# A change to a kernel

A Trainium2 kernel in raw Bass. Each change is traced through the code before it is run; then its result is given, and at the end why.

## The inputs

From the reference program:

~~~python
D_MODEL = 1024
BATCH = 1
SEQ = 256
DEPTH = 2
CONV_WIDTH = D_MODEL // 2
CONV_GROUPS = 8
CONV_KERNEL = 31
N_HEADS = 8
HEAD_DIM = 64
N_KV_HEADS = 2
GQA = N_HEADS // N_KV_HEADS
ATTN_WIDTH = N_HEADS * HEAD_DIM
KV_WIDTH = N_KV_HEADS * HEAD_DIM
MIX_WIDTH = CONV_WIDTH + ATTN_WIDTH
N_BRANCH = 3
IN_WIDTH = 2 * CONV_WIDTH + ATTN_WIDTH + 6 * KV_WIDTH + N_HEADS * N_BRANCH
CMP_BLOCK = 32
CMP_STRIDE = 16
CMP_HIDDEN = 256
SEL_BLOCK = 64
SEL_TOPK = 8
WINDOW = 512
Q_BLOCK = 128
FORCE_BONUS = 1e4
NEG_INF = -1e30
D_FF = 2816
N_EXPERTS = 8
TOP_K = 2
D_FF_EXPERT = 3584
N_DENSE = (DEPTH + 1) // 2
N_MOE = DEPTH // 2
EPS = 1e-6
kernel_name = "hymba_conformer_nsa_moe_block"
_drawn_inputs = setup_inputs
def setup_inputs(seed: int = 0) -> dict:
    key = jax.random.key(seed)
    ks = jax.random.split(key, 32)
    def nrm(k, shape, scale):
        return jax.random.normal(k, shape, jnp.float32) * scale
    L, Dh = DEPTH, HEAD_DIM
    return {
        "x": nrm(ks[0], (BATCH, SEQ, D_MODEL), 1.0),
        "attn_norm_g": 1.0 + nrm(ks[1], (L, D_MODEL), 0.02),
        "w_in": nrm(ks[2], (L, D_MODEL, IN_WIDTH), D_MODEL ** -0.5),
        "conv_dw_w": nrm(ks[3], (L, CONV_KERNEL, CONV_WIDTH), CONV_KERNEL ** -0.5),
        "conv_dw_b": nrm(ks[4], (L, CONV_WIDTH), 0.02),
        "conv_ln_g": 1.0 + nrm(ks[5], (L, CONV_WIDTH), 0.02),
        "conv_ln_b": nrm(ks[6], (L, CONV_WIDTH), 0.02),
        "q_norm_g": 1.0 + nrm(ks[7], (L, Dh), 0.02),
        "k_norm_g": 1.0 + nrm(ks[8], (L, N_BRANCH, Dh), 0.02),
        "cmp_pos_k": nrm(ks[9], (L, CMP_BLOCK, Dh), 0.1),
        "cmp_pos_v": nrm(ks[10], (L, CMP_BLOCK, Dh), 0.1),
        "cmp_k_w1": nrm(ks[11], (L, CMP_BLOCK * Dh, CMP_HIDDEN), (CMP_BLOCK * Dh) ** -0.5),
        "cmp_k_b1": nrm(ks[12], (L, CMP_HIDDEN), 0.02),
        "cmp_k_w2": nrm(ks[13], (L, CMP_HIDDEN, Dh), CMP_HIDDEN ** -0.5),
        "cmp_k_b2": nrm(ks[14], (L, Dh), 0.02),
        "cmp_v_w1": nrm(ks[15], (L, CMP_BLOCK * Dh, CMP_HIDDEN), (CMP_BLOCK * Dh) ** -0.5),
        "cmp_v_b1": nrm(ks[16], (L, CMP_HIDDEN), 0.02),
        "cmp_v_w2": nrm(ks[17], (L, CMP_HIDDEN, Dh), CMP_HIDDEN ** -0.5),
        "cmp_v_b2": nrm(ks[18], (L, Dh), 0.02),
        "w_out": nrm(ks[19], (L, MIX_WIDTH, D_MODEL), MIX_WIDTH ** -0.5),
        "ffn_norm_g": 1.0 + nrm(ks[20], (L, D_MODEL), 0.02),
        "dense_w1": nrm(ks[21], (N_DENSE, D_MODEL, D_FF), D_MODEL ** -0.5),
        "dense_w3": nrm(ks[22], (N_DENSE, D_MODEL, D_FF), D_MODEL ** -0.5),
        "dense_w2": nrm(ks[23], (N_DENSE, D_FF, D_MODEL), D_FF ** -0.5),
        "router_w": nrm(ks[24], (N_MOE, D_MODEL, N_EXPERTS), D_MODEL ** -0.5),
        "moe_w1": nrm(ks[25], (N_MOE, N_EXPERTS, D_MODEL, D_FF_EXPERT), D_MODEL ** -0.5),
        "moe_w3": nrm(ks[26], (N_MOE, N_EXPERTS, D_MODEL, D_FF_EXPERT), D_MODEL ** -0.5),
        "moe_w2": nrm(ks[27], (N_MOE, N_EXPERTS, D_FF_EXPERT, D_MODEL), D_FF_EXPERT ** -0.5),
    }
def setup_inputs(seed=0):
    import zlib
    import numpy as np
    out = dict(_drawn_inputs(seed))
    spreads = {}
    factors = {'q_norm_g': 2.689,
     'k_norm_g': 4.149,
     'cmp_pos_k': 3.113,
     'cmp_k_b1': 8.0,
     'cmp_k_b2': 6.557,
     'cmp_v_b1': 2.822,
     'cmp_v_b2': 3.737}
    for name, (base, spread) in spreads.items():
        noise = np.random.default_rng([zlib.crc32(name.encode()), seed]).standard_normal(out[name].shape)
        drawn = base * np.exp(spread * noise) if base else spread * noise
        out[name] = __import__('jax').numpy.asarray(drawn.astype(out[name].dtype))
    for name, factor in factors.items():
        out[name] = (out[name] * factor).astype(out[name].dtype)
    return out
~~~

## The kernel

This version passes the check below. Parts that the changes do not touch are left out, as marked.

~~~python
from contextlib import ExitStack
import concourse.bass as bass
from concourse import mybir
P = 128
BANK = 512
ALU = mybir.AluOpType
ACT = mybir.ActivationFunctionType
F32 = mybir.dt.float32
F32R = mybir.dt.float32r
I32 = mybir.dt.int32
AX_X = mybir.AxisListType.X
NEG = -1e30
EPS = 1e-6
def hymba_trunk(nc, x, w_in, cmp_k_w1, cmp_v_w1, w_out, dense_w1, dense_w3, dense_w2,
                moe_w1, moe_w3, moe_w2, small, rows, router, out):
    S, D = x.shape
    L = w_in.shape[0]
    CONV = w_out.shape[1] // 2
    HD, KV, G = 64, 2, 4
    H = KV * G
    TAPS = 31
    CMP_BLOCK, CMP_STRIDE = 32, 16
    NCMP = (S - CMP_BLOCK) // CMP_STRIDE + 1
    CPAD = 32
    MC = CPAD + NCMP
    HID = cmp_k_w1.shape[2]
    FD = dense_w1.shape[1]
    E, FE = moe_w1.shape[0], moe_w1.shape[2]
    NT = S // P
    KD = D // P
    NH = D // BANK
    CC = CONV // P
    LP = CMP_BLOCK * HD // P
    ZA = w_in.shape[2] - 2 * CONV
    AW = H * HD
    KC0, VC0, KS0, VS0, KW0, VW0, GL0 = [AW + i * KV * HD for i in range(7)]
    PAD = TAPS - 1
    CAP = P
    PASSES = S // CAP
    FCH = FE // BANK
    FB = BANK // P
    PAIR = 2
# ... lines 43 to 49 left out
    NSM = at
    assert small.shape[2] == NSM
    SLOTS, SLOT, PIECE, RAW, SPLIT = 4, 8 * BANK, 4 * BANK, 7, 3
    DG = 2 * P
    NDG = FD // DG
# ... lines 55 to 67 left out
    piece_of = {key: n for n, key in enumerate(pieces)}
    BASE = len(pieces)
# ... lines 70 to 73 left out
    XS = len(expert_stream)
# ... lines 75 to 77 left out
    with ctx:
        def sb(name, shape, dt=F32):
            return ctx.enter_context(nc.sbuf_tensor(name, shape, dt))
        def sem(name):
            return ctx.enter_context(nc.semaphore(name))
# ... lines 83 to 91 left out
        ident = sb("ident", [P, P])
        before = sb("before", [P, P])
# ... lines 94 to 124 left out
        ARENA = 11944
        mixT = attention_phase.enter_context(nc.sbuf_tensor("mixT", [P, KD, S], F32))
        arena = attention_phase.enter_context(nc.sbuf_tensor("arena", [P, ARENA], F32))
        def carve(sizes):
            at, got = 0, []
            for n in sizes:
                got.append(arena[:, at:at + n])
                at += n
            assert at <= ARENA, at
            return got
# ... lines 135 to 146 left out
        hidT = pt_[:, 1536:1536 + 4 * CPAD * 2].rearrange("p (a n) -> p a n", a=4)
        blkT = pt_[:, 2048:2048 + 2 * LP * 2 * CPAD].rearrange("p (a l m) -> p a l m", a=2, l=LP)
        hn_flat = hn[:].rearrange("p i d -> p (i d)")
        qn = hn_flat[:, 0:NT * AW].rearrange("p (i g k d) -> p i g k d", i=NT, g=G, k=KV)
        kn = hn_flat[:, NT * AW:NT * AW + NT * 2 * P].rearrange("p (i b k d) -> p i b k d", i=NT, b=2, k=KV)
        scores = hn_flat[:, 0:2 * BANK].rearrange("p (a n) -> p a n", a=2)
        probs = hn_flat[:, 2 * BANK:4 * BANK].rearrange("p (a n) -> p a n", a=2)
        cpT = sq_[:, 0:NT * BANK].rearrange("p (i n) -> p i n", i=NT)
        attention_phase.close()
        def sb_d(name, shape, dt=F32):
            return dense_phase.enter_context(nc.sbuf_tensor(name, shape, dt))
        hT_hi, hT_lo = sb_d("hT_hi", [P, KD, S], F32R), sb_d("hT_lo", [P, KD, S], F32R)
        dact_hi, dact_lo = sb_d("dact_hi", [P, 2, S], F32R), sb_d("dact_lo", [P, 2, S], F32R)
        dsg, dact = sb_d("dsg", [P, 2, 2 * S]), sb_d("dact", [P, 2, 2 * S])
        dense_phase.close()
        def sb_e(name, shape, dt=F32):
            return expert_phase.enter_context(nc.sbuf_tensor(name, shape, dt))
        h_hi, h_lo = sb_e("h_hi", [P, NT, D], F32R), sb_e("h_lo", [P, NT, D], F32R)
        xe_hi = sb_e("xe_hi", [P, KD, PAIR * CAP], F32R)
        xe_lo = sb_e("xe_lo", [P, KD, PAIR * CAP], F32R)
        actT_hi, actT_lo = sb_e("actT_hi", [P, 2, BANK], F32R), sb_e("actT_lo", [P, 2, BANK], F32R)
        ye_hi, ye_lo = sb_e("ye_hi", [P, D], F32R), sb_e("ye_lo", [P, D], F32R)
        sel = sb_e("sel", [P, NT, PAIR * CAP], F32R)
        selT = sb_e("selT", [P, S], F32R)
        slot_weight = sb_e("slot_weight", [P, 1])
# ... lines 172 to 174 left out
        bank = [ctx.enter_context(nc.psum_tensor(f"bank{b}", [P, BANK], F32)) for b in range(8)]
# ... lines 176 to 202 left out
        wo_psum, x_ready = sem("wo_psum"), sem("x_ready")
        w_hi_ready, w_lo_ready, w_used = sem("w_hi_ready"), sem("w_lo_ready"), sem("w_used")
# ... lines 205 to 215 left out
        xe_psum, xe_ready = sem("xe_psum"), sem("xe_ready")
# ... lines 217 to 219 left out
        def slot(n):
            return ring[:, (n % SLOTS) * SLOT:(n % SLOTS + 1) * SLOT]
        def raw(t):
            return ring[:, (t % RAW) * PIECE:(t % RAW + 1) * PIECE]
# ... lines 224 to 236 left out
        def view(kind, l, c):
            _, k, n = source(kind, l, c)
            return slot(slot_of[kind, l, c])[:, 0:k * n].rearrange("p (k n) -> p k n", k=k)
        def split_views(t, k):
            return [w[t % SPLIT][:].rearrange("p (k n) -> p k n", k=k) for w in (w_hi, w_lo)]
        def last_read(key):
            kind, l, c = key
            if kind[0] == "d":
                return w_lo_ready, piece_of[key] + 1
            return {"win": (glu_psum, CC * (l + 1)) if c < 2 else (z_psum, 6 * l + 2 * (c - 1)),
                    "cmp": (hid_psum, 2 * l + c + 1),
                    "wout": (wo_psum, 2 * NT * l + NH * (NT - 1) + c + 1)}[kind]
        def wait_slot(eng, kind, l, c):
            n = slot_of[kind, l, c]
            eng.wait_ge(slot_arrived[n % SLOTS], 16 * (n // SLOTS + 1))
        def nth(j, each, n):
            if j is None:
                return n
            pair, h = j
            return pair * (PAIR * each) + (h * each + n)
        def wait_raw(eng, t, j=None):
            eng.wait_ge(piece_arrived[t % RAW], nth(j, 16 * XS // RAW, 16 * (t // RAW + 1)))
# ... lines 259 to 264 left out
        NU = len(units)
        group_last = [max(n for n, un in enumerate(units) if un[0] == gi) for gi in range(len(groups))]
        def exp_count(l, n):
            return l * sum(un[5] for un in units) + sum(un[5] for un in units[:n + 1])
        BACK = (3, 5, 6, 7)
        QB = KD // 2
        XE_BANK = (1, 3, 7, 0, 2, 1, 3, 7)
        XE_AFTER = {5: 1, 6: 2, 7: 3}
        block = ctx.enter_context(nc.Block())
        @block.sync
        def _(sp):
            for i in range(NT):
                sp.dma_start(x_sb[:, i, :], x[i * P:(i + 1) * P, :]).then_inc(x_loaded, 16)
            tenant = {}
            for key in stream:
                if key in slot_of:
                    n = slot_of[key]
                    parts, dst, arrived = (2 * (n % SLOTS), 2 * (n % SLOTS) + 1), slot(n), slot_arrived[n % SLOTS]
                else:
                    t = piece_of[key]
                    parts, dst, arrived = (t % RAW,), raw(t), piece_arrived[t % RAW]
                for before_it in dict.fromkeys(tenant[q] for q in parts if q in tenant):
                    sp.wait_ge(*last_read(before_it))
                tenant.update({q: key for q in parts})
                src, k, m = source(*key)
                sp.dma_start(dst[:, 0:k * m].rearrange("p (k n) -> p k n", k=k), src).then_inc(arrived, 16)
            def stream_expert(j, e, first):
                w1 = moe_w1[e].rearrange("(k p) n -> p k n", p=P)
                w3 = moe_w3[e].rearrange("(k p) n -> p k n", p=P)
                w2 = moe_w2[e].rearrange("(k p) n -> p k n", p=P)
                for m, (kind, c, half) in enumerate(expert_stream):
                    t = BASE + m
                    if first and m < RAW:
                        for before_it in dict.fromkeys([tenant[t % RAW]]):
                            sp.wait_ge(*last_read(before_it))
                    else:
                        sp.wait_ge(w_lo_ready, j * XS + (t - RAW + 1))
                    if kind == "e2":
                        src = w2[:, c * FB + 2 * half:c * FB + 2 * half + 2, :]
                        dst = raw(t).rearrange("p (k n) -> p k n", k=2)
                    else:
                        src = (w1 if kind == "e1" else w3)[:, 4 * half:4 * half + 4, c * BANK:(c + 1) * BANK]
                        dst = raw(t).rearrange("p (k n) -> p k n", k=4)
                    sp.dma_start(dst, src).then_inc(piece_arrived[t % RAW], 16)
            stream_expert(0, 0, True)
            with sp.Fori(1, E) as j:
                stream_expert(j, j, False)
            sp.wait_ge(trips_ready, 1)
            pairs = sp.value_load(trips_i[0:1, 0:1], min_val=E // PAIR, max_val=PASSES * E // PAIR)
            with sp.If(pairs > E // PAIR):
                with sp.Fori(E, PASSES * E) as j:
                    stream_expert(j, j - E, False)
            sp.wait_ge(trips_done, 1)
            for i in range(NT):
                sp.dma_start(out[i * P:(i + 1) * P, :], x_sb[:, i, :]).then_inc(stored, 16)
            sp.wait_ge(stored, 16 * NT)
        @block.gpsimd
        def _(pl):
            nc.gpsimd.memset(ident[:], 0.0).then_inc(const_step, 1)
            nc.gpsimd.memset(ones[:], 1.0).then_inc(const_step, 1)
            nc.gpsimd.memset(causal[:], 0.0).then_inc(const_step, 1)
            nc.gpsimd.memset(cmask[:], 1.0).then_inc(const_step, 1)
            nc.gpsimd.memset(cneg[:], 0.0).then_inc(const_step, 1)
            nc.gpsimd.memset(group_mean[:], 1.0 / HD).then_inc(const_step, 1)
            nc.gpsimd.memset(minus_half[:], -0.5).then_inc(const_step, 1)
            nc.gpsimd.memset(before[:], 1.0).then_inc(const_step, 1)
            nc.gpsimd.iota(iota_f[:], pattern=[[1, P]], base=0, channel_multiplier=0,
                           allow_small_or_imprecise_dtypes=True).then_inc(const_step, 1)
            nc.gpsimd.iota(eidx[:], pattern=[[0, NT], [1, E]], base=0, channel_multiplier=0,
                           allow_small_or_imprecise_dtypes=True).then_inc(const_step, 1)
            pl.wait_ge(const_step, 10)
            nc.gpsimd.affine_select(out=ident[:], in_=ident[:], compare_op=ALU.not_equal, fill=1.0, base=0,
                                    pattern=[[-1, P]], channel_multiplier=1).then_inc(const_ready, 1)
            nc.gpsimd.affine_select(out=causal[:, P:], in_=causal[:, P:], compare_op=ALU.is_ge, fill=NEG, base=0,
                                    pattern=[[-1, P]], channel_multiplier=1).then_inc(const_ready, 1)
            for m, fill in ((cmask, 0.0), (cneg, NEG)):
                nc.gpsimd.affine_select(out=m[:], in_=m[:], compare_op=ALU.is_ge, fill=fill,
                                        base=-(CMP_BLOCK - 1), pattern=[[P, NT], [-CMP_STRIDE, NCMP]],
                                        channel_multiplier=1).then_inc(const_ready, 1)
            nc.gpsimd.affine_select(out=before[:], in_=before[:], compare_op=ALU.is_ge, fill=0.0, base=-1,
                                    pattern=[[1, P]], channel_multiplier=-1).then_inc(const_ready, 1)
            for n, p0 in enumerate((0, HD)):
                pl.wait_ge(const_ready, 5 + n)
                blk = group_mean[p0:p0 + HD, HD - p0:2 * HD - p0]
                nc.gpsimd.memset(blk, 0.0).then_inc(const_ready, 1)
            pl.wait_ge(const_ready, 7)
            nc.gpsimd.memset(u[:, :, 0:PAD], 0.0).then_inc(pads_ready, 1)
            nc.gpsimd.memset(cp[:], 0.0).then_inc(pads_ready, 1)
            for l in range(L):
                for m in (2 * l, 2 * l + 1):
                    if m % 2 == 0:
                        for i in range(NT):
                            pl.wait_ge(ms_ready, NT * m + i + 1)
                            nc.gpsimd.tensor_tensor(rms[:, i:i + 1], ss[:, i:i + 1], minus_half[:, 0:1],
                                                    ALU.pow).then_inc(rms_ready, 1)
                        pl.wait_ge(stat_ready, l + 1)
                        nc.gpsimd.tensor_tensor(rstat[:], stat[:], minus_half[:], ALU.pow).then_inc(rstat_ready, 1)
                        pl.wait_ge(rstat_ready, l + 1)
                        pl.wait_ge(cstat_ready, l + 1)
                        nc.gpsimd.tensor_tensor(cstat[0:MC, 1:2], cstat[0:MC, 0:1], minus_half[0:MC, 0:1],
                                                ALU.pow).then_inc(rcstat_ready, 1)
                    else:
                        pl.wait_ge(rcstat_ready, l + 1)
                        pl.wait_ge(centred_ready, 2 * (l + 1))
                        nc.gpsimd.tensor_tensor(u[:, :, PAD:], y[:], y[:], ALU.mult).then_inc(squares_ready, 1)
                        pl.wait_ge(squares_ready, l + 1)
                        for i in range(NT):
                            pl.wait_ge(ms_ready, NT * m + i + 1)
                            nc.gpsimd.tensor_tensor(rms[:, i:i + 1], ss[:, i:i + 1], minus_half[:, 0:1],
                                                    ALU.pow).then_inc(rms_ready, 1)
        @block.scalar
        def _(sc):
# ... lines 377 to 379 left out
            def p_(l, name, i=0, n=1):
                return par[:, l, col[name] + i:col[name] + i + n]
            def square_sums(m):
                if m == 0:
                    sc.wait_ge(x_loaded, 16 * NT)
                for i in range(NT):
                    if m > 0:
                        sc.wait_ge(x_ready, 4 * (m - 1) + NH * (i + 1))
                    nc.scalar.activation(hn[:, i, :], x_sb[:, i, :], ACT.Square,
                                         accum_out=ss[:, i:i + 1]).then_inc(ss_ready, 1)
            def high_part(t, j=None):
                wait_raw(sc, t, j)
                if t >= SPLIT:
                    sc.wait_ge(w_used, nth(j, XS, t - SPLIT + 1))
                nc.scalar.copy(w_hi[t % SPLIT][:], raw(t)).then_inc(w_hi_ready, 1)
            for l in range(L):
                square_sums(2 * l)
# ... lines 397 to 403 left out
                for n in range(6):
                    c, i = divmod(n, NT)
                    w = min(BANK, ZA - c * BANK)
                    sc.wait_ge(z_psum, 6 * l + n + 1)
                    nc.scalar.copy(z[:, i, c * BANK:c * BANK + w], bank[2 + n][:, 0:w]).then_inc(z_ready, 1)
                sc.wait_ge(z_ready, 6 * l + 6)
                for i in range(NT):
# ... lines 411 to 418 left out
                sc.wait_ge(cmp_psum, 2 * l + 2)
                nc.scalar.copy(vc[0:MC, :], bank[6][0:MC, 0:HD]).then_inc(vc_ready, 1)
                def exponentials(n):
                    gi, kv, i, b, h0, nh = units[n]
                    keys = (i + 1) * P
                    sc.wait_ge(s_ready, NU * l + n + 1)
                    if n >= 2:
                        sc.wait_ge(pT_psum, NU * l + n - 1)
                    for h in range(nh):
                        nc.scalar.activation(probs[:, n % 2, h * keys:(h + 1) * keys],
                                             scores[:, n % 2, h * keys:(h + 1) * keys], ACT.Exp,
                                             bias=negmax[:, n % 2, h:h + 1],
                                             accum_out=psumr[:, n % 2, h:h + 1]).then_inc(exp_ready, 1)
# ... lines 432 to 436 left out
                def evacuate_cpT():
                    sc.wait_ge(cpT_psum, l + 1)
                    for i in range(NT):
                        nc.scalar.copy(cpT[0:2 * CPAD, i, :], bank[6 + i][0:2 * CPAD, :]).then_inc(cpT_ready, 1)
                def evacuate_pT(n):
                    gi, kv, i, b, h0, nh = units[n]
                    sc.wait_ge(pT_psum, NU * l + n + 1)
                    if gi >= 2:
                        sc.wait_ge(o_psum, 4 * l + gi - 1)
                    dst = probsT[:, gi % 2, b, 0:i + 1, h0 * P:(h0 + nh) * P]
                    src = bank[2 + n % 2][:].rearrange("p (k n) -> p k n", k=i + 1)
                    nc.scalar.copy(dst, src).then_inc(pT_ready, 1)
                def evacuate_o(gi):
                    kv, i = groups[gi]
                    sc.wait_ge(o_psum, 4 * l + gi + 1)
                    r = slice(kv * HD, (kv + 1) * HD)
                    nc.scalar.copy(mixT[r, CC:CC + G, i * P:(i + 1) * P],
                                   bank[4 + i][r, :].rearrange("p (g t) -> p g t", g=G)).then_inc(mix_ready, 1)
# ... lines 455 to 473 left out
                square_sums(2 * l + 1)
                if l == 0:
                    for q in range(4):
                        i, h = divmod(q, 2)
                        sc.wait_ge(hT_ready, 4 * (2 * l + 1) + q + 1)
                        nc.scalar.copy(hT_hi[:, 4 * h:4 * h + 4, i * P:(i + 1) * P],
                                       hT[:, 4 * h:4 * h + 4, i * P:(i + 1) * P]).then_inc(hTs_hi, 1)
                    high_part(piece_of["d1", 0, 0])
                    high_part(piece_of["d3", 0, 0])
                    for g in range(NDG + 1):
                        if g >= 1:
                            sc.wait_ge(dact_ready, g)
                            if g >= 2:
                                sc.wait_ge(w_used, piece_of["d2", 0, g - 2] + 1)
                            nc.scalar.copy(dact_hi[:].rearrange("p a t -> p (a t)"),
                                           dact[:, (g - 1) % 2, :]).then_inc(dact_hi_ready, 1)
                            high_part(piece_of["d2", 0, g - 1])
                        if g < NDG:
                            sc.wait_ge(w_used, piece_of["d1", 0, g] + 1)
                            if g >= 2:
                                sc.wait_ge(dact_ready, g - 1)
                            nc.scalar.activation(dsg[:, g % 2, :], bank[4 + g % 2][:], ACT.Silu).then_inc(dsg_ready, 1)
                        if g + 1 < NDG:
                            high_part(piece_of["d1", 0, g + 1])
                            high_part(piece_of["d3", 0, g + 1])
            sc.wait_ge(lse_ready, 1)
            nc.scalar.activation(rv[:, 3, :], rv[:, 2, :], ACT.Exp).then_inc(lexp_ready, 1)
            for q in range(4):
                i, h = divmod(q, 2)
                sc.wait_ge(hback_psum, q + 1)
                nc.scalar.copy(h_hi[:, i, h * BANK:(h + 1) * BANK], bank[4 + q][:]).then_inc(h_hi_ready, 1)
            def gathered(pair, q):
                sc.wait_ge(xe_psum, pair * (2 * QB) + (q + 1))
                k = 2 * (q % QB)
                nc.scalar.copy((xe_hi, xe_lo)[q // QB][:, k:k + 2, :],
                               bank[XE_BANK[q]][:].rearrange("p (k s) -> p k s", k=2)).then_inc(xe_ready, 1)
            def scaled_high(j):
                sc.wait_ge(w_used, nth(j, XS, BASE))
                sc.wait_ge(selT_ready, nth(j, 2, 2))
                for n in range(NH):
                    nc.scalar.activation(ye_hi[:, n * BANK:(n + 1) * BANK], bank[5 + n][:], ACT.Copy,
                                         scale=slot_weight[:, 0:1]).then_inc(ye_hi_ready, 1)
# ... lines 516 to 519 left out
            with sc.Fori(0, pairs) as pair:
                nc.scalar.activation(cstat[:, 1:2], ones[:, 0:1], ACT.Silu)
                for h in range(PAIR):
                    j = pair, h
                    def used(kind, c, half=1):
                        sc.wait_ge(w_used, nth(j, XS, BASE + xplace[kind, c, half] + 1))
                    def actT_high(c):
                        sc.wait_ge(actT_psum, nth(j, FCH, c + 1))
                        nc.scalar.copy(actT_hi[:, c % 2, :], bank[4][:]).then_inc(actT_hi_ready, 1)
                    done = 0
                    for c in range(FCH):
# ... lines 531 to 542 left out
                        if c == 3:
                            sc.wait_ge(selT_psum, nth(j, 1, 1))
                            nc.scalar.copy(selT[:], bank[7][:, 0:S]).then_inc(selT_ready, 1)
                            nc.scalar.copy(slot_weight[:], bank[7][:, S:S + 1]).then_inc(selT_ready, 1)
                    while done < xplace["e2", FCH - 1, 0]:
                        high_part(BASE + done, j)
# ... lines 549 to 560 left out
        def _(dv):
            steps = [0]
            def link(ins):
                steps[0] += 1
                ins.then_inc(dve_step, 1)
                dv.wait_ge(dve_step, steps[0])
            V = nc.vector
            def p_(l, name, i=0, n=1):
                return par[:, l, col[name] + i:col[name] + i + n]
            dv.wait_ge(const_ready, 7)
            dv.wait_ge(pads_ready, 2)
            def normalise(m, products=None):
                l, ffn = divmod(m, 2)
                for i in range(NT):
                    for n in range(NH if m > 0 else 0):
                        if products is not None:
                            dv.wait_ge(products, 4 * l + NH * i + n + 1)
                        add_to_x(2 * n + i, i, n).then_inc(x_ready, 1)
                    dv.wait_ge(ss_ready, NT * m + i + 1)
                    V.tensor_scalar(ss[:, i:i + 1], ss[:, i:i + 1], 1.0 / D, EPS, ALU.mult, ALU.add).then_inc(ms_ready, 1)
# ... lines 581 to 592 left out
            def add_to_x(b, i, n):
                part = x_sb[:, i, n * BANK:(n + 1) * BANK]
                return V.tensor_tensor(part, part, bank[b][:], ALU.add)
            def low_part(t, j=None):
                dv.wait_ge(w_hi_ready, nth(j, XS, t + 1))
                V.tensor_tensor(w_lo[t % SPLIT][:], raw(t), w_hi[t % SPLIT][:].bitcast(F32),
                                ALU.subtract).then_inc(w_lo_ready, 1)
            conv_n = [0]
            TAP_A, TAP_B = 20, 26
            for l in range(L):
                if l == 0:
                    normalise(0)
                def glu(c):
                    dv.wait_ge(sig_ready, CC * l + c + 1)
                    V.tensor_tensor(u[:, c, PAD:], bank[c % 2][:, 0:S], sig[:, c % 2, :], ALU.mult).then_inc(u_ready, 1)
# ... lines 608 to 677 left out
                def masked_scores(n):
                    gi, kv, i, b, h0, nh = units[n]
                    keys = (i + 1) * P
                    dv.wait_ge(s_psum, NU * l + n + 1)
                    if n >= 2:
                        dv.wait_ge(exp_ready, exp_count(l, n - 2))
                    s3 = scores[:, n % 2, :].rearrange("p (h k) -> p h k", h=nh)
                    link(V.tensor_tensor(s3, bank[n % 2][:].rearrange("p (h k) -> p h k", h=nh),
                                         causal[:, 2 * P - keys:].unsqueeze(1).to_broadcast([P, nh, keys]), ALU.add))
                    V.tensor_reduce(negmax[:, n % 2, 0:nh], s3, AX_X, ALU.max, negate=True).then_inc(s_ready, 1)
# ... lines 688 to 710 left out
                V.tensor_tensor(cflat, cflat, cmx[:].unsqueeze(2).to_broadcast([P, NT * H, NCMP]),
                                ALU.subtract).then_inc(cs_ready, 1)
                dv.wait_ge(cexp_ready, NT * (l + 1))
                for i in range(NT):
# ... lines 715 to 726 left out
                for n in range(NU):
# ... lines 728 to 738 left out
                    if n == 2:
                        for h in range(2):
                            dv.wait_ge(mean_psum, 2 * l + h + 1)
                            part = y[:, 2 * h:2 * h + 2, :]
                            V.tensor_tensor(part, part, bank[6 + h][:].rearrange("p (c t) -> p c t", c=2),
                                            ALU.subtract).then_inc(centred_ready, 1)
                    if n == 6:
                        dv.wait_ge(var_psum, 2 * l + 2)
# ... lines 747 to 755 left out
                if l == 0:
                    for q in range(4):
                        i, h = divmod(q, 2)
                        part = (slice(None), slice(4 * h, 4 * h + 4), slice(i * P, (i + 1) * P))
                        dv.wait_ge(hTs_hi, q + 1)
                        V.tensor_tensor(hT_lo[part], hT[part], hT_hi[part].bitcast(F32), ALU.subtract) \
                            .then_inc(hTs_ready, 1)
                    low_part(piece_of["d1", 0, 0])
                    low_part(piece_of["d3", 0, 0])
                    for g in range(NDG + 1):
                        if g >= 1:
                            dv.wait_ge(dact_hi_ready, g)
                            V.tensor_tensor(dact_lo[:].rearrange("p a t -> p (a t)"), dact[:, (g - 1) % 2, :],
                                            dact_hi[:].rearrange("p a t -> p (a t)").bitcast(F32), ALU.subtract) \
                                .then_inc(dact_lo_ready, 1)
                            low_part(piece_of["d2", 0, g - 1])
                        if g + 1 < NDG:
                            low_part(piece_of["d1", 0, g + 1])
                        if g < NDG:
                            dv.wait_ge(dsg_ready, g + 1)
                            dv.wait_ge(w_used, piece_of["d3", 0, g] + 1)
                            V.tensor_tensor(dact[:, g % 2, :], dsg[:, g % 2, :], bank[6 + g % 2][:],
                                            ALU.mult).then_inc(dact_ready, 1)
                        if g + 1 < NDG:
                            low_part(piece_of["d3", 0, g + 1])
                    dv.wait_ge(w_used, BASE)
                    normalise(2 * l + 2)
            def r_(a):
                return rt[:, a]
            def bc(v):
                return v.unsqueeze(2).to_broadcast([P, NT, E])
            dv.wait_ge(logit_psum, 1)
            link(V.tensor_copy(r_(0), bank[0][:, 0:NT * E].rearrange("p (i e) -> p i e", i=NT)))
            def first_max(logit, top, onehot, tmp, idx):
                link(V.tensor_reduce(top, r_(logit), AX_X, ALU.max))
                link(V.tensor_tensor(r_(tmp), r_(logit), bc(top), ALU.is_equal))
                link(V.scalar_tensor_tensor(out=r_(tmp), in0=r_(tmp), scalar=-float(E), in1=eidx[:],
                                            op0=ALU.mult, op1=ALU.add))
                link(V.tensor_reduce(idx, r_(tmp), AX_X, ALU.min))
                link(V.tensor_scalar(idx, idx, float(E), None, ALU.add))
                link(V.tensor_tensor(r_(onehot), eidx[:], bc(idx), ALU.is_equal))
            first_max(0, rv[:, 0, :], 1, 2, rv[:, 4, :])
            link(V.scalar_tensor_tensor(out=r_(3), in0=r_(1), scalar=-3e38, in1=r_(0), op0=ALU.mult, op1=ALU.add))
            first_max(3, rv[:, 1, :], 4, 2, rv[:, 5, :])
            V.tensor_tensor(rv[:, 2, :], rv[:, 1, :], rv[:, 0, :], ALU.subtract).then_inc(lse_ready, 1)
            V.tensor_tensor(r_(5), r_(1), r_(4), ALU.add).then_inc(chosen_ready, 1)
            dv.wait_ge(lexp_ready, 1)
# ... lines 803 to 822 left out
            def select(pair):
                for i in range(NT):
                    for h in range(PAIR):
                        V.tensor_scalar(sel[:, i, h * CAP:(h + 1) * CAP], iota_f[:],
                                        pos_tab[:, i, bass.ds(pair * PAIR + h, 1)], None,
                                        ALU.is_equal).then_inc(sel_ready, 1)
            select(0)
            for q in range(4):
                i, h = divmod(q, 2)
                dv.wait_ge(h_hi_ready, q + 1)
                V.tensor_tensor(h_lo[:, i, h * BANK:(h + 1) * BANK], bank[4 + q][:],
                                h_hi[:, i, h * BANK:(h + 1) * BANK].bitcast(F32), ALU.subtract).then_inc(h_split, 1)
            def scaled_low(j):
                dv.wait_ge(selT_ready, nth(j, 2, 2))
                for n in range(NH):
                    dv.wait_ge(ye_hi_ready, nth(j, NH, n + 1))
                    V.scalar_tensor_tensor(out=ye_lo[:, n * BANK:(n + 1) * BANK], in0=bank[5 + n][:],
                                           scalar=slot_weight[:, 0:1],
                                           in1=ye_hi[:, n * BANK:(n + 1) * BANK].bitcast(F32),
                                           op0=ALU.mult, op1=ALU.subtract).then_inc(ye_lo_ready, 1)
            def add_back(j):
                for q, b in enumerate(BACK):
                    i, n = divmod(q, 2)
                    dv.wait_ge(back_psum, nth(j, 4, q + 1))
                    add_to_x(b, i, n).then_inc(added, 1)
# ... lines 848 to 851 left out
            with dv.Fori(0, pairs) as pair:
                for h in range(PAIR):
                    j = pair, h
                    def used(kind, c, half=1):
                        dv.wait_ge(w_used, nth(j, XS, BASE + xplace[kind, c, half] + 1))
                    def actT_low(c):
                        dv.wait_ge(actT_hi_ready, nth(j, FCH, c + 1))
                        V.tensor_tensor(actT_lo[:, c % 2, :], bank[4][:], actT_hi[:, c % 2, :].bitcast(F32),
                                        ALU.subtract).then_inc(actT_ready, 1)
                    done = 0
                    for c in range(FCH):
# ... lines 863 to 877 left out
                        if c == 0:
                            add_back(j)
                        if c == 3 and h == PAIR - 1:
                            dv.wait_ge(selT_psum, nth(j, 1, 1))
                            select(pair + 1)
                    while done <= xplace["e2", FCH - 1, 0]:
                        low_part(BASE + done, j)
                        done += 1
                    actT_low(FCH - 1)
                    low_part(BASE + xplace["e2", FCH - 1, 1], j)
            scaled_low((pairs, 0))
            add_back((pairs, 0))
            dv.wait_ge(added, pairs * (PAIR * 4) + 5)
            V.memset(cmx[:], 0.0).then_inc(trips_done, 1)
        @block.tensor
        def _(pe):
            T = nc.tensor
            pe.wait_ge(const_ready, 7)
            def transpose_rows(m):
                for i in range(NT):
                    pe.wait_ge(hn_ready, NT * m + i + 1)
                    for h in range(2):
                        for k in range(4):
                            last = T.transpose(bank[4 + 2 * i + h][:, k * P:(k + 1) * P],
                                               hn[:, i, (4 * h + k) * P:(4 * h + k + 1) * P], ident[:])
                        last.then_inc(hT_psum, 1)
                pe.wait_ge(hT_ready, 4 * (m + 1))
            def product(dst, lhs, rhs, chunks):
                for n, k in enumerate(chunks):
                    last = T.matmul(dst, lhs(k), rhs(k), start=(n == 0), stop=(n == len(chunks) - 1))
                return last
            for l in range(L):
                transpose_rows(2 * l)
# ... lines 911 to 936 left out
                for a in range(2):
# ... lines 938 to 942 left out
                    T.matmul(bank[5 + a][0:MC, 0:HID], ones[r0:r0 + 1, 0:MC], rows_sb[r0:r0 + 1, a * HID:(a + 1) * HID],
                             start=False, stop=True).then_inc(hid_psum, 1)
                pe.wait_ge(qkn_ready, 8 * (l + 1))
                for i in range(NT):
# ... lines 947 to 955 left out
                def score(n):
                    gi, kv, i, b, h0, nh = units[n]
                    keys = (i + 1) * P
                    if n >= 2:
                        pe.wait_ge(s_ready, NU * l + n - 1)
                    r = slice(kv * HD, (kv + 1) * HD)
                    for h in range(nh):
                        last = T.matmul(bank[n % 2][:, h * keys:(h + 1) * keys], qT[r, h0 + h, i * P:(i + 1) * P],
                                        kT[r, b, 0:keys], start=True, stop=True)
                    last.then_inc(s_psum, 1)
# ... lines 966 to 976 left out
                for a in range(2):
# ... lines 978 to 980 left out
                    T.matmul(bank[5 + a][0:MC, 0:HD], ones[r0:r0 + 1, 0:MC],
                             rows_sb[r0:r0 + 1, 2 * HID + a * HD:2 * HID + (a + 1) * HD],
                             start=False, stop=True).then_inc(cmp_psum, 1)
                pe.wait_ge(kcn_ready, l + 1)
                T.transpose(bank[7][:, 0:MC], kcn[0:MC].rearrange("p e d -> p (e d)"),
                            ident[0:MC, 0:MC]).then_inc(kcT_psum, 1)
                pe.wait_ge(kcT_ready, l + 1)
                pe.wait_ge(vc_ready, l + 1)
# ... lines 989 to 996 left out
                def transpose_probs(n):
                    gi, kv, i, b, h0, nh = units[n]
                    keys = (i + 1) * P
                    pe.wait_ge(p_ready, NU * l + n + 1)
                    if n >= 2:
                        pe.wait_ge(pT_ready, NU * l + n - 1)
                    for k in range(i + 1):
                        for h in range(nh):
                            last = T.transpose(bank[2 + n % 2][:, (k * nh + h) * P:(k * nh + h + 1) * P],
                                               probs[:, n % 2, h * keys + k * P:h * keys + (k + 1) * P], ident[:])
                    last.then_inc(pT_psum, 1)
# ... lines 1008 to 1045 left out
                for i in range(NT):
                    pe.wait_ge(mix_ready, 4 * l + KV * (i + 1))
                    for n in range(NH):
                        wait_slot(pe, "wout", l, n)
                        w = view("wout", l, n)
                        for k in list(range(CC, KD)) + list(range(CC)):
                            if k == 0 and n == 0 and i == 0:
                                pe.wait_ge(conv_mix, CC * (l + 1))
                            last = T.matmul(bank[2 * n + i][:], mixT[:, k, i * P:(i + 1) * P], w[:, k, :],
                                            start=(k == CC), stop=(k == CC - 1))
                        last.then_inc(wo_psum, 1)
                transpose_rows(2 * l + 1)
                if l == 0:
                    pe.wait_ge(hTs_ready, 4)
                    def up(kind, g):
                        t = piece_of[kind, 0, g]
                        pe.wait_ge(w_lo_ready, t + 1)
                        if g >= 2:
                            pe.wait_ge(dact_ready, g - 1)
                        hi, lo = split_views(t, KD)
                        for f in range(2):
                            dst = bank[(4 if kind == "d1" else 6) + g % 2][:, f * S:(f + 1) * S]
                            c = slice(f * P, (f + 1) * P)
                            for k in range(KD):
                                T.matmul(dst, hi[:, k, c], hT_hi[:, k, :], start=(k == 0), stop=False)
                                T.matmul(dst, hi[:, k, c], hT_lo[:, k, :], start=False, stop=False)
                                last = T.matmul(dst, lo[:, k, c], hT_hi[:, k, :], start=False, stop=(k == KD - 1))
                        last.then_inc(w_used, 1)
                    def down(g):
                        t = piece_of["d2", 0, g]
                        pe.wait_ge(w_lo_ready, t + 1)
                        pe.wait_ge(dact_lo_ready, g + 1)
                        hi, lo = split_views(t, 2)
                        for f in range(2):
                            first, end = g == 0 and f == 0, g == NDG - 1 and f == 1
                            for n in range(NH):
                                c = slice(n * BANK, (n + 1) * BANK)
                                for i in range(NT):
                                    dst, r = bank[2 * n + i][:], slice(i * P, (i + 1) * P)
                                    T.matmul(dst, dact_hi[:, f, r], hi[:, f, c], start=first, stop=False)
                                    T.matmul(dst, dact_hi[:, f, r], lo[:, f, c], start=False, stop=False)
                                    last = T.matmul(dst, dact_lo[:, f, r], hi[:, f, c], start=False, stop=end)
                        last.then_inc(w_used, 1)
                    for g in range(NDG):
                        up("d1", g)
                        up("d3", g)
                        if g >= 1:
                            down(g - 1)
                    down(NDG - 1)
            for i in range(NT):
                last = product(bank[0][:, i * E:(i + 1) * E], lambda k: hT[:, k, i * P:(i + 1) * P],
                               lambda k: router_sb[:, k, :], range(KD))
            last.then_inc(logit_psum, 1)
            for i in range(NT):
                for h in range(2):
                    for k in range(4):
                        last = T.transpose(bank[4 + 2 * i + h][:, k * P:(k + 1) * P],
                                           hT[:, 4 * h + k, i * P:(i + 1) * P], ident[:])
                    last.then_inc(hback_psum, 1)
            pe.wait_ge(chosen_ready, 1)
            chosen = rt[:, 5]
            T.matmul(bank[1][:, 0:E], before[:], chosen[:, 0, :], start=True, stop=True)
            T.matmul(bank[1][:, E:2 * E], ones[:], chosen[:, 0, :], start=True, stop=False)
            T.matmul(bank[1][:, E:2 * E], before[:], chosen[:, 1, :], start=False, stop=True)
            T.matmul(bank[1][:, 2 * E:3 * E], ones[:], chosen[:, 0, :], start=True, stop=False)
            T.matmul(bank[1][:, 2 * E:3 * E], ones[:], chosen[:, 1, :], start=False, stop=True).then_inc(pos_psum, 1)
            def gather(q):
                src, b = (h_hi, h_lo)[q // QB], XE_BANK[q]
                for k in range(2):
                    kk = 2 * (q % QB) + k
                    for i in range(NT):
                        last = T.matmul(bank[b][:, k * S:(k + 1) * S], src[:, i, kk * P:(kk + 1) * P],
                                        sel[:, i, :], start=(i == 0), stop=(i == NT - 1))
                last.then_inc(xe_psum, 1)
            pe.wait_ge(sel_ready, NT * PAIR)
            pe.wait_ge(h_split, 4)
            for q in range(2 * QB):
                if q in XE_AFTER:
                    pe.wait_ge(xe_ready, XE_AFTER[q])
                gather(q)
            def scatter(j):
                pe.wait_ge(selT_ready, nth(j, 2, 2))
                pe.wait_ge(ye_lo_ready, nth(j, NH, NH))
                for q, b in enumerate(BACK):
                    i, n = divmod(q, 2)
                    r, c = slice(i * P, (i + 1) * P), slice(n * BANK, (n + 1) * BANK)
                    T.matmul(bank[b][:], selT[:, r], ye_hi[:, c], start=True, stop=False)
                    T.matmul(bank[b][:], selT[:, r], ye_lo[:, c], start=False, stop=True).then_inc(back_psum, 1)
            pe.wait_ge(trips_ready, 1)
            pairs = pe.value_load(trips_i[0:1, 0:1], min_val=E // PAIR, max_val=PASSES * E // PAIR)
            with pe.Fori(0, pairs) as pair:
                for h in range(PAIR):
                    j = pair, h
                    own = slice(h * CAP, (h + 1) * CAP)
                    def split_piece(kind, c, half, k):
                        t = BASE + xplace[kind, c, half]
                        pe.wait_ge(w_lo_ready, nth(j, XS, t + 1))
                        return split_views(t, k)
                    def up(kind, c):
                        dst = bank[(0 if kind == "e1" else 2) + c % 2][:]
                        if kind == "e1" and c >= 2:
                            pe.wait_ge(act_ready, nth(j, FCH, c - 1))
                        for half in range(2):
                            hi, lo = split_piece(kind, c, half, 4)
                            for k in range(4):
                                kk = 4 * half + k
                                T.matmul(dst, xe_hi[:, kk, own], hi[:, k, :], start=(kk == 0), stop=False)
                                T.matmul(dst, xe_hi[:, kk, own], lo[:, k, :], start=False, stop=False)
                                last = T.matmul(dst, xe_lo[:, kk, own], hi[:, k, :], start=False, stop=(kk == KD - 1))
                            last.then_inc(w_used, 1)
                    def transposes(c):
                        pe.wait_ge(act_ready, nth(j, FCH, c + 1))
                        if c >= 1:
                            pe.wait_ge(actT_ready, nth(j, FCH, c))
                        for k in range(FB):
                            last = T.transpose(bank[4][:, k * P:(k + 1) * P], act[:, c % 2, k * P:(k + 1) * P],
                                               ident[:])
                        last.then_inc(actT_psum, 1)
                    def down(c, half):
                        pe.wait_ge(actT_ready, nth(j, FCH, c + 1))
                        hi, lo = split_piece("e2", c, half, 2)
                        for k in range(2):
                            f = slice((2 * half + k) * P, (2 * half + k + 1) * P)
                            first, end = c == 0 and half == 0 and k == 0, c == FCH - 1 and half == 1 and k == 1
                            for n in range(NH):
                                dst, r = bank[5 + n][:], slice(n * BANK, (n + 1) * BANK)
                                T.matmul(dst, actT_hi[:, c % 2, f], hi[:, k, r], start=first, stop=False)
                                T.matmul(dst, actT_hi[:, c % 2, f], lo[:, k, r], start=False, stop=False)
                                last = T.matmul(dst, actT_lo[:, c % 2, f], hi[:, k, r], start=False, stop=end)
                        last.then_inc(w_used, 1)
                    if h == 0:
                        pe.wait_ge(xe_ready, pair * (2 * QB) + 2 * QB)
# ... lines 1178 to 1217 left out
def kernel(**inputs):
# ... lines 1219 to 1223 left out
    B, S, D = a["x"].shape
    L, P = a["w_in"].shape[0], 128
    HD, KV, G = 64, 2, 4
    def cols(v):
        return v.reshape(L, -1, P).transpose(0, 2, 1)
    def both(v):
        return np.concatenate([v, v], axis=2).transpose(0, 2, 1)
    def positions(v):
        return v.reshape(L, -1, 2, HD).transpose(0, 2, 3, 1).reshape(L, P, -1)
    def second(v):
        return v.reshape(L, -1, P, HD).transpose(0, 2, 1, 3).reshape(L, P, -1)
# ... lines 1235 to 1253 left out
    for name, v in args:
        v = np.ascontiguousarray(v)
        arrays["in_" + name] = v
        aps.append(nc.dram_tensor("in_" + name, v.shape, mb.dt.from_np(v.dtype), kind="ExternalInput").ap())
    out = nc.dram_tensor("out_0", (S, D), mb.dt.float32, kind="ExternalOutput").ap()
# ... lines 1259 to 1262 left out
~~~

## The check

Each version is built for the chip and then run in the instruction-level simulator with its race detector on. The run must end, and the outputs must be finite and agree with the reference within bounds. A version can fail by a data race, a semaphore race, a deadlock, NaN or inf, wrong values, a read of memory that it has not written, or a refusal by the build. The simulator fills memory that was never written with NaN and refuses most reads of bytes that still belong to an earlier tile.

## Change 1, to the kernel above

~~~diff
--- before.py
+++ after.py
@@ -156,7 +156,7 @@
         def sb_d(name, shape, dt=F32):
             return dense_phase.enter_context(nc.sbuf_tensor(name, shape, dt))
         hT_hi, hT_lo = sb_d("hT_hi", [P, KD, S], F32R), sb_d("hT_lo", [P, KD, S], F32R)
-        dact_hi, dact_lo = sb_d("dact_hi", [P, 2, S], F32R), sb_d("dact_lo", [P, 2, S], F32R)
+        dact_hi, dact_lo = sb_d("dact_hi", [P, 2, 2, S], F32R), sb_d("dact_lo", [P, 2, 2, S], F32R)
         dsg, dact = sb_d("dsg", [P, 2, 2 * S]), sb_d("dact", [P, 2, 2 * S])
         dense_phase.close()
         def sb_e(name, shape, dt=F32):
@@ -483,9 +483,9 @@
                     for g in range(NDG + 1):
                         if g >= 1:
                             sc.wait_ge(dact_ready, g)
-                            if g >= 2:
-                                sc.wait_ge(w_used, piece_of["d2", 0, g - 2] + 1)
-                            nc.scalar.copy(dact_hi[:].rearrange("p a t -> p (a t)"),
+                            if g >= 3:
+                                sc.wait_ge(w_used, piece_of["d2", 0, g - 3] + 1)
+                            nc.scalar.copy(dact_hi[:, (g - 1) % 2].rearrange("p a t -> p (a t)"),
                                            dact[:, (g - 1) % 2, :]).then_inc(dact_hi_ready, 1)
                             high_part(piece_of["d2", 0, g - 1])
                         if g < NDG:
@@ -765,8 +765,10 @@
                     for g in range(NDG + 1):
                         if g >= 1:
                             dv.wait_ge(dact_hi_ready, g)
-                            V.tensor_tensor(dact_lo[:].rearrange("p a t -> p (a t)"), dact[:, (g - 1) % 2, :],
-                                            dact_hi[:].rearrange("p a t -> p (a t)").bitcast(F32), ALU.subtract) \
+                            V.tensor_tensor(dact_lo[:, (g - 1) % 2].rearrange("p a t -> p (a t)"),
+                                            dact[:, (g - 1) % 2, :],
+                                            dact_hi[:, (g - 1) % 2].rearrange("p a t -> p (a t)").bitcast(F32),
+                                            ALU.subtract) \
                                 .then_inc(dact_lo_ready, 1)
                             low_part(piece_of["d2", 0, g - 1])
                         if g + 1 < NDG:
@@ -893,8 +895,14 @@
         def _(pe):
             T = nc.tensor
             pe.wait_ge(const_ready, 7)
+            def keep_busy(b, n):
+                for _ in range(n):
+                    T.transpose(bank[b][:, 0:P], ident[:], ident[:])
             def transpose_rows(m):
                 for i in range(NT):
+                    if m > 0 and i == 1:
+                        pe.wait_ge(x_ready, 4 * (m - 1) + 1)
+                        keep_busy(0, 24)
                     pe.wait_ge(hn_ready, NT * m + i + 1)
                     for h in range(2):
                         for k in range(4):
@@ -1056,6 +1064,7 @@
                         last.then_inc(wo_psum, 1)
                 transpose_rows(2 * l + 1)
                 if l == 0:
+                    keep_busy(0, 50)
                     pe.wait_ge(hTs_ready, 4)
                     def up(kind, g):
                         t = piece_of[kind, 0, g]
@@ -1082,9 +1091,9 @@
                                 c = slice(n * BANK, (n + 1) * BANK)
                                 for i in range(NT):
                                     dst, r = bank[2 * n + i][:], slice(i * P, (i + 1) * P)
-                                    T.matmul(dst, dact_hi[:, f, r], hi[:, f, c], start=first, stop=False)
-                                    T.matmul(dst, dact_hi[:, f, r], lo[:, f, c], start=False, stop=False)
-                                    last = T.matmul(dst, dact_lo[:, f, r], hi[:, f, c], start=False, stop=end)
+                                    T.matmul(dst, dact_hi[:, g % 2, f, r], hi[:, f, c], start=first, stop=False)
+                                    T.matmul(dst, dact_hi[:, g % 2, f, r], lo[:, f, c], start=False, stop=False)
+                                    last = T.matmul(dst, dact_lo[:, g % 2, f, r], hi[:, f, c], start=False, stop=end)
                         last.then_inc(w_used, 1)
                     for g in range(NDG):
                         up("d1", g)
@@ -1117,6 +1126,7 @@
                         last = T.matmul(bank[b][:, k * S:(k + 1) * S], src[:, i, kk * P:(kk + 1) * P],
                                         sel[:, i, :], start=(i == 0), stop=(i == NT - 1))
                 last.then_inc(xe_psum, 1)
+            keep_busy(2, 36)
             pe.wait_ge(sel_ready, NT * PAIR)
             pe.wait_ge(h_split, 4)
             for q in range(2 * QB):
@@ -1131,6 +1141,7 @@
                     r, c = slice(i * P, (i + 1) * P), slice(n * BANK, (n + 1) * BANK)
                     T.matmul(bank[b][:], selT[:, r], ye_hi[:, c], start=True, stop=False)
                     T.matmul(bank[b][:], selT[:, r], ye_lo[:, c], start=False, stop=True).then_inc(back_psum, 1)
+            keep_busy(4, 30)
             pe.wait_ge(trips_ready, 1)
             pairs = pe.value_load(trips_i[0:1, 0:1], min_val=E // PAIR, max_val=PASSES * E // PAIR)
             with pe.Fori(0, pairs) as pair:
~~~

### Trace

1. The hunks, in order.
 - `dact_hi`, `dact_lo` gain a leading slot axis: `[P, 2, 2, S]`, float32r, in `dense_phase`.
 - ACT: the wait before the `dact_hi` copy goes from `g - 2` to `g - 3`; the copy goes to slot `(g - 1) % 2`.
 - DVE: the `dact_lo` subtract reads and writes slot `(g - 1) % 2`.
 - PE: new `keep_busy(b, n)`, fp32 transposes of `ident` into `bank[b][:, 0:P]`; inside `transpose_rows` at m > 0, i == 1, it runs 24 times on bank 0 after a wait on `x_ready`.
 - PE: `keep_busy(0, 50)` before `hTs_ready`.
 - PE `down`: operands indexed by `g % 2`.
 - PE: `keep_busy(2, 36)` before `sel_ready`.
 - PE: `keep_busy(4, 30)` before `trips_ready`.

2. Does the dense phase still fit? Bytes per partition: `hT_hi` and `hT_lo` 8192 each, `dact_hi` and `dact_lo` now 4096 each, `dsg` and `dact` 4096 each, total 32768 (was 28672). The attention phase holds `mixT` 8192 plus `arena` 47776 = 55968. The expert phase holds 16384 + 16384 + 8192 + 8192 + 2048 + 1024 + 4 = 52228. These phases are closed one after another, so the printed allocation reuses one region whose peak is attention. The peak does not grow.

3. What lies under the added 4096 bytes? If both phases start at one base, the old dense tensors reached arena element (28672 - 8192) / 4 = 5120, and the new ones reach 6144. `dsg` and `dact` shift up by 4096 bytes. Temporary attention data is dead there: `mixT` was consumed before `wo_psum`, and dense writes begin after `hT_ready`. Data meant to survive into layer 1 would be damaged, and `u[:, :, 0:PAD]` and `cp` are zeroed only once. Where `u` and `cp` live is in left-out lines, so this remains an open risk and not a finding.

4. Are the dense slots safe on ACT? The copy at g writes group g-1.
 - g=1 writes slot 0 and g=2 writes slot 1, both without an older dense occupant.
 - g=3 writes slot 0, held by group 0, and waits for `piece_of["d2", 0, 0] + 1`, which is `down(0)`.
 - g=7 writes slot 0, held by group 4, and waits on d2 of 4.
 - g=11, the last with NDG = 2816 / 256 = 11, writes group 10 in slot 0 and waits on d2 of 8, the former tenant.
 
 The PE order is d1 0, d3 0, d1 1, d3 1, d2 0, and so on. ACT's `high_part` calls run in that same order, so the count names that `down`. The slot distance matches the wait distance.

5. Could DVE still be reading the old `dact_hi`? `down(g-3)` waits `dact_lo_ready` at g-2, raised by the subtract that read that slot. The ACT wait on `w_used` therefore covers both PE and DVE readers.

6. Is the DVE write of `dact_lo` ordered behind PE? DVE waits `dact_hi_ready >= g`, which ACT raises only after its own wait for d2 g-3. At g=3, slot 0 of `dact_lo` was read by `down(0)`, already complete. The subtract reads `dact_hi[:, (g - 1) % 2]`, just written. PE at `down(g)` uses `g % 2` after `dact_lo_ready >= g + 1`; for group 10 that is count 11 and slot 0, as written. Names and indices agree.

7. Did the removed nearer wait protect anything else?
 - The `w_hi` slots have their own wait in `high_part`, `t - SPLIT + 1`.
 - `dact[g % 2]` is rewritten at g after DVE waited `dact_hi_ready >= g`, so ACT has finished group g-2.
 - `dsg[g % 2]` is guarded by `dact_ready >= g - 1`.
 - PE banks 4 to 7 are guarded in `up` by the same count.

 Nothing hung on the removed wait, and a weaker wait adds no cycle.

8. Are the operands legal? `dact_hi[:, (g - 1) % 2]` has shape P, 2, S, matching `"p a t -> p (a t)"` and the 512 columns of `dact`. `dact_hi[:, g % 2, f, r]` is P by 128. The dtype is unchanged.

9. Bank 0 in `transpose_rows`: is a DVE read still open? `add_to_x(2 * n + i, i, n)` reads bank 0 only for i=0, n=0, the first `x_ready` increment of each m.
 - m=1: PE waits for 1.
 - m=2: PE waits for 5; `normalise(2)` raises 5 to 8.
 - m=3: PE waits for 9, out of 9 to 12.

 The adds for i=1, on banks 1 and 3, may be running and are untouched. The Trainium skill's page on PSUM makes a collision a matter of the same bank and quadrant, and bank 0 is disjoint from these.

10. Could that wait deadlock? PE has already passed `hn_ready` for i=0, whose rows need both i=0 adds (`square_sums` waits `4 * (m - 1) + NH * (i + 1)`). The `x_ready` count is already there. No cycle arises.

11. Do the scratch writes damage a result in bank 0? The wout or dense sums there have been added to x. Dense `down(0)` opens with `start=first` true, and the logits through `product` use start at n == 0. The layer 1 products in bank 0 are left out, but bank 0 already held foreign sums at that point before the change. `keep_busy(0, 50)` follows `transpose_rows(1)`, so the same wait covers it; the next user is `down(0)`. `ident` is complete behind `const_ready` 7.

12. `keep_busy(2, 36)`: who reads bank 2? The last printed reader is the add for i=0, n=1 of m=3, finished before `square_sums(3)` passes 10 and so before `hn_ready` and `hT_ready`, which PE has awaited. Logits are in bank 0, positions in bank 1, and the transposed rows in 4 to 7. The next user is `gather(4)`, issued later on PE with start true at i == 0; the skill's PSUM page says matmuls start and complete in program order. It closes.

13. `keep_busy(4, 30)`: bank 4 carries the q=0 rows back, read by ACT into `h_hi` and by DVE into `h_lo`. PE passed `pe.wait_ge(h_split, 4)`; each `h_lo` step first waits `h_hi_ready`, so both reads are done. Pending `gathered` copies use `XE_BANK` = 1, 3, 7, 0, 2, without 4. Could primed reads at pair 0, such as `scaled_high` on `bank[5 + n]` or `BACK` = 3, 5, 6, 7, see scratch data? Neither list holds 4. The next writer is `transposes(0)`, on PE itself.

14. Weighing. No printed line yields a race, a cycle or an illegal operand. The riskiest new access is the ACT write to `dact_hi` two groups ahead, closed by `sc.wait_ge(w_used, piece_of["d2", 0, g - 3] + 1)`; next is the bank 0 scratch, closed by `x_ready`. The residual risk is a persistent pad under arena elements 5120 to 6144. The forecast is a pass.

Verdict before the run: it passes the check (chance of passing: 86 in 100).

### Result

The version passed the check. It also gave the right result on a Trainium2 chip.

## Why change 1 passed

A near version failed with a data race:

~~~text
PsumBankConflict: PSUM bank conflict (core 0): Activation READ(bank2) and the earlier PE WRITE(bank2) both use PSUM bank 2, partitions 0-31, and nothing orders them: the earlier instruction is PE instruction #2284 and engine Activation is only synchronized with PE instructions through #2265.
Prior Instruction I-6383 :  PE Matmult out=[dt.float32@bank2_set:[[512, 128], [1, 128]]] in=[dt.float32@ident_set:[[128, 128], [1, 128]], dt.float32@ident_set:[[128, 128], [1, 128]]] start_tensor_calc=True stop_tensor_calc=True is_transpose=True tile_size=(128, 128) tile_position=(0, 0) 
[cut]
~~~

From that version to this one:

~~~diff
--- before.py
+++ after.py
@@ -1142,5 +1142,5 @@
                     T.matmul(bank[b][:], selT[:, r], ye_hi[:, c], start=True, stop=False)
                     T.matmul(bank[b][:], selT[:, r], ye_lo[:, c], start=False, stop=True).then_inc(back_psum, 1)
-            keep_busy(2, 30)
+            keep_busy(4, 30)
             pe.wait_ge(trips_ready, 1)
             pairs = pe.value_load(trips_i[0:1, 0:1], min_val=E // PAIR, max_val=PASSES * E // PAIR)
~~~

The easiest place to break was the scratch bank of the `keep_busy` placed after the gathers. PE issues it without waiting for ACT to empty the gathered banks. `XE_AFTER` makes PE wait only for `xe_ready` 1, 2 and 3, so the copies for q = 3 to 7 may still be pending. They read `XE_BANK` entries 0, 2, 1, 3, 7.

Bank 4 is in neither `XE_BANK` nor `BACK`. Its earlier readers are the `h_hi` copy and the `h_lo` subtract for q = 0, and `pe.wait_ge(h_split, 4)` stands before the gathers. Its next printed writer is `transposes(0)`, on PE.

The near version used `keep_busy(2, 30)`. Bank 2 holds the result of `gather(4)`. The message names a PE transpose of `ident` into bank 2 (#2284) and an Activation read synchronised only through #2265. The read is likely `gathered` for q = 4. After `gather(4)` come three gathers of four matmuls, which would put #2284 at the seventh scratch transpose if every PE number is one of these instructions. `keep_busy(2, 36)` is safe: it precedes `gather(4)`, whose `xe_psum` increment orders the ACT read behind it.

The rule, that two engines may not use one bank and quadrant unordered, comes from the message and the PSUM page. The printed code supplies the orders.

The trace in hindsight. The forecast was right. Step 13 decided it: bank 4's readers are closed by `h_split` 4, and the pending copies do not use bank 4. Recounted, the dense total of 32768 bytes, the x_ready waits 1, 5 and 9, and the slot distance g - 3 all hold. Step 3 left open whether persistent data lay under the grown tensors. The passing run and the right chip result settle that no such harm showed for these inputs. Steps 3 and 11 rested partly on left-out lines: the place of `u` and `cp`, and the layer 1 products in bank 0.

To carry over. When filler transposes are added on PE, list every copy of that PSUM bank still pending on another engine at that point, and find the PE wait that covers it. The same bank may be safe before the gathers and unsafe after them.
